# A change to a kernel

A Trainium2 kernel in raw Bass. Each change is traced through the code before it is run; then its result is given, and at the end why.

## The inputs

From the reference program:

~~~python
D_MODEL = 1024
BATCH = 1
SEQ = 256
DEPTH = 2
CTX_LEN = 256
GRID_W = 64
POOL_WIDTH = 512
POOL_WINDOWS = (2, 4, 8, 16)
POOL_GROUPS = len(POOL_WINDOWS)
POOL_GC = POOL_WIDTH // POOL_GROUPS
N_HEADS = 4
HEAD_DIM = 64
V_DIM = 2 * HEAD_DIM
QK_WIDTH = N_HEADS * 2 * HEAD_DIM
ATTN_WIDTH = N_HEADS * V_DIM
MIX_WIDTH = POOL_WIDTH + ATTN_WIDTH
IN_WIDTH = POOL_WIDTH + 2 * QK_WIDTH + ATTN_WIDTH
ROT_AXIS = HEAD_DIM // 2
ROPE_BASE = 10000.0
D_FF = 4 * D_MODEL
Q_BLOCK = 128
N_ADA = 6
EPS = 1e-6
N_EVEN = (DEPTH + 1) // 2
N_ODD = DEPTH // 2
A_HEADS = 8
A_HEAD_DIM = 64
A_WIDTH = A_HEADS * A_HEAD_DIM
MOBA_BLOCK = 256
MOBA_TOPK = 3
Q_CHUNK = 64
ROPE_THETA = 10000.0
B_HEADS = 8
B_HEAD_K = 32
B_HEAD_V = 64
B_KEY_WIDTH = B_HEADS * B_HEAD_K
B_VAL_WIDTH = B_HEADS * B_HEAD_V
GLA_GATE_RANK = 16
GLA_GATE_NORM = 16.0
GLA_CHUNK = 64
MIX_WIDTH_2 = A_WIDTH + B_VAL_WIDTH
EVEN_PROJ = 3 * A_WIDTH + 2 * B_KEY_WIDTH + B_VAL_WIDTH + GLA_GATE_RANK + B_VAL_WIDTH
def setup_inputs(seed=0):
    out = dict(first_inputs(seed))
    for name, value in second_inputs(seed + 1).items():
        if name != "x":
            out[name + "_2"] = value
    return out
def setup_inputs(seed=0):
    import zlib
    import numpy as np
    out = dict(_drawn_inputs(seed))
    spreads = {}
    factors = {'g_mix': 3.302,
     'lam_q2': 2.757,
     'lam_k2': 3.224,
     'g_subln': 4.524,
     'ffn_norm_g_2': 5.909,
     'final_norm_g_2': 22.885,
     'ev_gla_norm_g_2': 3.064,
     'od_b_a_2': 200.0,
     'od_b_x_2': 200.0,
     'od_w_in_2': 26.432,
     'od_conv_w_2': 27.096,
     'od_conv_b_2': 64.0,
     'od_w_a_2': 64.0,
     'od_w_x_2': 64.0,
     'od_lambda_2': 64.0,
     'od_w_out_2': 26.504,
     'ffn_conv_b_2': 3.389}
    for name, (base, spread) in spreads.items():
        noise = np.random.default_rng([zlib.crc32(name.encode()), seed]).standard_normal(out[name].shape)
        drawn = base * np.exp(spread * noise) if base else spread * noise
        out[name] = __import__('jax').numpy.asarray(drawn.astype(out[name].dtype))
    for name, factor in factors.items():
        out[name] = (out[name] * factor).astype(out[name].dtype)
    return out
~~~

## The kernel

This version passes the check below. Parts that the changes do not touch are left out, as marked.

~~~python
import concourse.bass as bass
from concourse import mybir
from contextlib import ExitStack
import math
import numpy as np
F32 = mybir.dt.float32
F32R = mybir.dt.float32r
I32 = mybir.dt.int32
ALU = mybir.AluOpType
ACT = mybir.ActivationFunctionType
AX_X = mybir.AxisListType.X
P = 128
D = 1024
KT = D // P
SEQ = 256
ALLT = 2 * SEQ
EPS = 1e-6
CH = 256
# ... lines 19 to 27 left out
ADA_START, ADA_WIN, ADA_MLP = 8, 12, 3
# ... lines 29 to 46 left out
CST = {"cos": 0, "sin": 256, "cos2": 512, "sin2": 768, "ident": 1024, "ones": 1152, "causal": 1280, "sel": 1408}
C_COLS = 1424
class Steps:
    def __init__(self, eng, sem):
        self.eng, self.sem, self.n, self.loop = eng, sem, 0, None
    def step(self, ins):
        ins.then_inc(self.sem, 1)
        self.n += 1
        return ins
    def join(self):
        self.eng.wait_ge(self.sem, self.n if self.loop is None else self.loop[0] * self.loop[1] + self.n)
# ... lines 58 to 64 left out
def build_program(nc, w_stream, w_ada, x_in, vec_in, cst_in, pool_mats, gla_masks, w_pool, w_gk, w_gk2,
                  out):
    ctx = ExitStack()
    with ctx:
        base = (nc.sbuf_base + 31) // 32 * 32
        top = [base]
        def place(name, shape, dt=F32, at=None):
            size = 4
            for d in shape[1:]:
                size *= d
            if at is None:
                at = top[0]
                top[0] += size
            return nc.alloc_sbuf_tensor_at(name, shape, dt, offset=at)
        x = place("x", [P, KT, ALLT])
        h_hi = place("h_hi", [P, KT, ALLT], F32R)
        h_lo = place("h_lo", [P, KT, ALLT], F32R)
        g_base = top[0]
        g_hi = place("g_hi", [P, KT, ALLT], F32R)
        g_lo = place("g_lo", [P, KT, ALLT], F32R)
        w_raw = place("w_raw", [P, 4, KT * CH])
        w_hi = place("w_hi", [P, 2, KT, CH], F32R)
        w_lo = place("w_lo", [P, 2, KT, CH], F32R)
        r_base = top[0]
        top[0] += 32768
        acc2 = place("acc2", [P, 2, ALLT])
        a_base = top[0]
        sq = place("sq", [P, 2, 2, ALLT])
        diag = place("diag", [P, 4, P])
        rows = place("rows", [P, CH])
        vec = place("vec", [P, V_COLS])
        cst = place("cst", [P, C_COLS])
        wp = place("wp", [P, 2, 4, P])
        c_win = place("c_win", [P, KT, C_ZERO + 32])
        ada = place("ada", [P, 2, 48, 2])
        mod = place("mod", [P, 2, 2, KT, 2])
        small = place("small", [P, 112])
        assert top[0] <= nc.sbuf_usable_end, top[0]
# ... lines 103 to 108 stand in the diff
        u_tok = place("u_tok", [P, 4, 512], at=r_base + 24 * KB)
        h_raw = place("h_raw", [P, 2, ALLT], at=a_base)
        ada_s = place("ada_s", [P, KT * CH], at=a_base)
        relu = place("relu", [P, 2, 2, ALLT], at=r_base + 16 * KB)
        relu2 = place("relu2", [P, 2, ALLT], at=r_base + 24 * KB)
        aq = place("aq", [P, 4, SEQ], at=r_base)
        ak = place("ak", [P, 4, SEQ], at=r_base + 4 * KB)
        av = place("av", [P, 2, 512], at=r_base + 8 * KB)
        bq = place("bq", [P, 2, SEQ], at=r_base + 12 * KB)
        bk = place("bk", [P, 2, SEQ], at=r_base + 14 * KB)
        bv = place("bv", [P, 2, 512], at=r_base + 16 * KB)
        bog = place("bog", [P, 4, SEQ], at=r_base + 20 * KB)
        bcum = place("bcum", [P, 2, SEQ], at=r_base + 24 * KB)
        wgk = place("wgk", [P, KT, 16], at=r_base + 26 * KB)
        wgk2 = place("wgk2", [16, SEQ], at=r_base + 26 * KB + 512)
        wgk_hi = place("wgk_hi", [P, KT, 16], F32R, at=r_base + 28 * KB + 512)
        wgk_lo = place("wgk_lo", [P, KT, 16], F32R, at=r_base + 29 * KB)
        gkT = place("gkT", [16, SEQ], at=r_base + 26 * KB + 1536)
        rot_tmp = place("rot_tmp", [P, 2, SEQ], at=r_base + 30 * KB)
        conv_y = place("conv_y", [P, 2, 2, SEQ], at=r_base)
        gelu_g = place("gelu_g", [P, 2, SEQ], at=r_base + 4 * KB)
        ffn_p = place("ffn_p", [P, 2, SEQ], at=r_base + 6 * KB)
        ffn_s = place("ffn_s", [P, 2, SEQ], at=r_base + 8 * KB)
        gate = place("gate", [P, KT, SEQ], at=r_base)
        od_s = place("od_s", [P, 2, SEQ], at=r_base)
        xr = place("xr", [P, KT, SEQ], at=r_base + 8 * KB)
        rg_r = place("rg_r", [P, KT, SEQ], at=r_base + 16 * KB)
        rg_i = place("rg_i", [P, KT, SEQ], at=r_base + 24 * KB)
# ... lines 137 to 164 left out
        ps = ctx.enter_context(nc.psum_tensor("ps", [P, 8, 512], F32))
        def sem(name):
            return ctx.enter_context(nc.semaphore(name))
        raw_in = [sem(f"raw_in{i}") for i in range(4)]
        hi_ready, lo_ready, gemm_done, psum_free = sem("hi_ready"), sem("lo_ready"), sem("gemm_done"), sem("psum_free")
        half_hi, half_lo, half_used = sem("half_hi"), sem("half_lo"), sem("half_used")
        c_ready, c_zero, col_done, ada_ready = sem("c_ready"), sem("c_zero"), sem("col_done"), sem("ada_ready")
        ada_start_in = [sem(f"ada_start_in{i}") for i in range(ADA_START)]
        ada_win_in = [sem(f"ada_win_in{i}") for i in range(2)]
        ada_mlp_in = [sem(f"ada_mlp_in{i}") for i in range(ADA_MLP)]
        ada_gap_in = [sem(f"ada_gap_in{i}") for i in range(ADA_GAP[0])]
        ada_done, rows_ready = sem("ada_done"), sem("rows_ready")
        vec_in_s, cst_in_s, x_in_s = sem("vec_in"), sem("cst_in"), sem("x_in")
        pool_in, glam_in, gk_in = sem("pool_in"), sem("glam_in"), sem("gk_in")
        lam_prod, lam_sum, lam_exp = sem("lam_prod"), sem("lam_sum"), sem("lam_exp")
        h_ready, g_ready = sem("h_ready"), sem("g_ready")
        sq_done, sq_used, ss_done, std_ready, diag_ready, rbc_ready = (
            sem("sq_done"), sem("sq_used"), sem("ss_done"), sem("std_ready"), sem("diag_ready"), sem("rbc_ready"))
        norm_raw, norm_hi, x_final = sem("norm_raw"), sem("norm_hi"), sem("x_final")
        relu_ready, ghi_ready = sem("relu_ready"), sem("ghi_ready")
        py_done, py_copied, po_done, po_hi, po_lo = (
            sem("py_done"), sem("py_copied"), sem("po_done"), sem("po_hi"), sem("po_lo"))
        scores, nmax, exps, wgt_ready, wgtT_done, wgtT_copied, pv_done = (
# ... lines 188 to 219 left out
        ones, ident, causal = C("ones", P), C("ident", P), C("causal", P)
# ... lines 221 to 231 left out
        rbc, rbc1 = acc2[:, 0, 0:SEQ], acc2[:, 0, SEQ:ALLT]
        cos_r, sin_r = acc2[:, 1, 0:SEQ], acc2[:, 1, SEQ:ALLT]
        def raw_gain(k, t):
            return S2[:, S2_GG + t:S2_GG + t + 1] if NORMS[k][0] == "raw2" else V(NORMS[k][1], t)
        NORMS = [("mod", 0, 0, ALLT), ("mod", 0, 1, ALLT), ("mod", 1, 0, ALLT), ("mod", 1, 1, SEQ),
                 ("raw2", None, None, ALLT), ("raw", "ffn_g0", None, SEQ), ("raw", "mix_g1", None, SEQ),
# ... lines 238 to 244 left out
            MOBA["T", _u], MOBA["V", _u], MOBA["O", _u] = (MOBA["S", _u] + _d for _d in (2, 3, 4))
        def moba_steps(c, end):
            slot = 2 * (c - 6) + 2 + end if c >= 6 else c - 4 if end else None
            return sorted((step for step, at in MOBA.items() if at == slot), key=lambda step: step[1])
        RG_TILES = [slice(0, 4), slice(4, 6), slice(6, 8)]
        block = ctx.enter_context(nc.Block())
# ... lines 251 to 259 stand in the diff
            for n in range(4, 8):
                sp.wait_ge(lo_ready, n - 3)
                sp.dma_start(w_raw[:, n % 4, :], w_stream[n]).then_inc(raw_in[n % 4], 16)
            with sp.Fori(2, N_CHUNKS // 4) as it:
                for r in range(4):
                    sp.wait_ge(lo_ready, it * 4 + (r - 3))
                    sp.dma_start(w_raw[:, r, :], w_stream[bass.ds(it * 4 + r, 1)].rearrange("a p n -> p (a n)"))\
                        .then_inc(raw_in[r], 16)
            for n in range(N_CHUNKS // 4 * 4, N_CHUNKS):
                sp.wait_ge(lo_ready, n - 3)
                sp.dma_start(w_raw[:, n % 4, :], w_stream[n]).then_inc(raw_in[n % 4], 16)
            sp.wait_ge(out_ready, KT)
            sp.dma_start(out, y_out[:, :, :]).then_inc(stored, 16)
            sp.wait_ge(stored, 16)
        @block.gpsimd
        def _(pool):
            pool.memset(sm(S_EPS), EPS).then_inc(eps_set, 1)
# ... lines 277 to 288 stand in the diff
                    pool.wait_ge(oT_done, 4)
                pool.dma_start((ada_r + ada_g)[i][:, :], w_ada[A_GAP1 + i]).then_inc(ada_gap_in[i], 16)
            for i in range(4 * ADA_MLP):
                if i == 2:
                    pool.wait_ge(h_ready, H0["mlp0"] + KT)
                else:
                    pool.wait_ge(ada_done, A_GAP1 + i + 1 if i < 2 else A_MLP + i - 2)
                pool.dma_start((ada_r[0], ada_r[1], ada_s)[i % 3][:, :], w_ada[A_MLP + i]).then_inc(ada_mlp_in[i % 3], 16)
            for i in range(ADA_GAP[1]):
                if i < 2:
                    pool.wait_ge(ada_done, A_MLP + 10 + i)
# ... lines 300 to 316 left out
            def ffn_products(l):
                with pool.Fori(0, 3) as it:
                    for j in range(3):
# ... lines 320 to 324 left out
                        PT(g_lo[:, 2 * j:2 * j + 2, 0:SEQ], ffn_p[:, :, :], g_hi[:, 2 * j:2 * j + 2, 0:SEQ].bitcast(F32),
                           ALU.subtract).then_inc(g_ready, 2)
            ffn_products(0)
            for c in range(4):
                pool.wait_ge(xc_hi, c + 1)
                t = slice(2 * c, 2 * c + 2)
                PT(xr_lo[:, t, :], xr[:, t, :], xr_hi[:, t, :].bitcast(F32), ALU.subtract).then_inc(g_ready, 2)
            ffn_products(1)
        @block.tensor
        def _(pe):
            mm = nc.tensor.matmul
            def same(n):
                return n
            def start_chunk(n, at, free=None):
                pe.wait_ge(half_lo, at(n + 1))
                if n >= 2:
                    pe.wait_ge(psum_free, at(n - 1 if free is None else free))
            def gemm_f(n, hi, lo, cols, ready, at=same, bank=None, free=None, middle=None, late=None):
# ... lines 343 to 345 left out
                for k in range(KT):
                    if k == KT // 2:
                        pe.wait_ge(lo_ready, at(n + 1))
# ... lines 349 to 363 left out
            def gemm_f_pair(n, hi, lo, cols, ready, at=same, free=(None, None), early=KT - 2,
                            middle=None):
                def part(n, ks):
                    s = n % 2
                    for k in ks:
                        if k == KT // 2:
                            pe.wait_ge(lo_ready, at(n + 1))
# ... lines 371 to 386 left out
                for c in range(2):
                    part(n + c, range(early, KT)).then_inc(gemm_done, 1)
            def gemm_1(n, middle, bank):
                start_chunk(n, same)
                pe.wait_ge(lo_ready, n + 1)
                s = n % 2
                for m in range(2):
                    for k in range(KT):
                        o = ps[:, bank, m * SEQ:(m + 1) * SEQ]
                        wh, wl = w_hi[:, s, k, m * P:(m + 1) * P], w_lo[:, s, k, m * P:(m + 1) * P]
                        mm(o, wh, h_hi[:, k, 0:SEQ], start=(k == 0), stop=False)
                        mm(o, wh, h_lo[:, k, 0:SEQ], start=False, stop=False)
                        last = mm(o, wl, h_hi[:, k, 0:SEQ], start=False, stop=(k == KT - 1))
# ... lines 400 to 408 left out
            def gemm_t(n, tiles, ready=None, bank=None, free=None, middle=None):
# ... lines 410 to 414 left out
                for i in range(tiles):
                    o = ps[:, bank + i // 2, (i % 2) * CH:(i % 2 + 1) * CH]
                    t = slice(i * P, (i + 1) * P)
                    for k in range(KT):
                        if i == 0 and k == KT // 2:
                            pe.wait_ge(lo_ready, n + 1)
                        mm(o, h_hi[:, k, t], w_hi[:, s, k, :], start=(k == 0), stop=False)
                        mm(o, h_lo[:, k, t], w_hi[:, s, k, :], start=False, stop=False)
                        last = mm(o, h_hi[:, k, t], w_lo[:, s, k, :], start=False, stop=(k == KT - 1))
# ... lines 424 to 428 left out
            def ada_chunk(i, group, weights, landed, count):
# ... lines 430 to 432 left out
                for k in range(KT):
                    j = k % 4
                    last = mm(ps[32 * j:32 * j + 32, 7, 0:CH], c_win[:, k, C_ZERO - 2 * i:C_ZERO - 2 * i + 32],
                              weights[:, k * CH:(k + 1) * CH], start=(i == 0 and k < 4), stop=True, tile_position=(0, 32 * j),
                              skip_group_check=True)
                last.then_inc(ada_done, 1)
            def ada_columns(group, n, it=None):
                pe.wait_ge(rows_ready, group + 1 if it is None else it + (group + 1))
                pe.wait_ge(ada_ready, group if it is None else it + group)
                for half in range(2):
                    last = mm(ps[:, 6, half * 2 * n:(half + 1) * 2 * n], rows[:, half * P:(half + 1) * P],
                              cst[:, CST["sel"]:CST["sel"] + 2 * n], start=True, stop=True)
                last.then_inc(col_done, 1)
            def norm_sums(k):
# ... lines 447 to 455 stand in the diff
                pe.wait_ge(diag_ready, k + 1)
                mm(ps[:, 5, 0:nt * P], ones, diag[:, 0:nt, :], start=True, stop=True).then_inc(rbc_ready, 1)
            def norm(k):
                norm_sums(k)
                norm_broadcast(k)
            def norm_gap(k, group, gap, sums_at, broadcast_at):
# ... lines 462 to 469 left out
                ada_columns(group, ADA_GAP[gap])
            def norm_inside(k):
                return {"middle": lambda: norm_sums(k), "late": lambda: norm_broadcast(k)}
            def pooling(streams, m0, bank):
                def mix_out(m, g):
# ... lines 475 to 477 left out
                    mm(ps[:, bank + m % 2, 0:SEQ], wp[:, m0 // 8, g, :], pool_y[:, m % 2, :], start=True, stop=True)\
                        .then_inc(po_done, 1)
                todo = [(g, s) for g in range(4) for s in range(streams)]
                for i, (g, s) in enumerate(todo):
# ... lines 482 to 484 left out
                    for t in range(2):
                        last = mm(ps[:, m % 2, 0:SEQ], u_tok[:, 2 * s + t, g * P:(g + 1) * P], pmat[:, t, g, :],
# ... lines 487 to 491 left out
            def attention(units, u0, q0, pool):
                def score(i):
# ... lines 494 to 497 left out
                    for a in range(2):
                        r = slice(64 * a, 64 * a + 64)
                        last = mm(ps[:, 2 + 2 * (u % 3) + a, 0:ALLT - k0], qT[r, hd, qt * P:(qt + 1) * P],
                                  kT[r, hd, k0:ALLT], start=True, stop=True)
                    last.then_inc(scores, 1)
                def transposes(i):
                    u, kb = u0 + i, (ALLT - units[i][2]) // P
# ... lines 505 to 510 left out
                def values(i):
                    qt, hd, k0 = units[i]
                    u, kb = u0 + i, (ALLT - k0) // P
# ... lines 514 to 516 left out
                    for b in range(kb):
                        last = mm(ps[:, 1, hd * P:(hd + 1) * P], wgtT[:, u % 2, b * P:(b + 1) * P],
# ... lines 519 to 539 left out
                return finish
            pe.wait_ge(c_ready, 1)
            for n in range(ADA_START):
                if n == 5:
                    ada_columns(0, 4)
                ada_chunk(n % 4, n // 4, (ada_r + ada_g)[n], ada_start_in[n], 16)
                if n == 1:
# ... lines 547 to 554 stand in the diff
            for l in range(2):
                n0 = N_WIN[l]
                hr = (h_ready, H0[f"win{l}"])
                for c in range(8):
                    n = n0 + c
                    if c < 4:
                        width = ALLT if l == 0 or c >= 2 else SEQ
                        gemm_f(n, h_hi, h_lo, slice(0, width), hr if c == 0 else None)
                    else:
                        gemm_t(n, 4 if l == 0 or c < 6 else 2)
                    if l == 0:
                        if c in (2, 4, 6):
                            ada_columns(1 + c // 2, 4)
# ... lines 568 to 579 left out
                for c in range(4):
                    n = N_WOUT[l] + c
                    gemm_f(n, h_hi, h_lo, slice(0, ALLT if l == 0 else SEQ), None, middle=finish if c == 0 else None)
# ... lines 583 to 586 left out
                width = slice(0, ALLT if l == 0 else SEQ)
                with pe.Fori(0, 4) as it:
# ... lines 589 to 593 left out
                    for c in range(8):
                        n = N_MLP[l] + c
                        if c < 4:
                            gemm_f(n, h_hi, h_lo, width, (h_ready, H0[f"mlp{l}"]) if c == 0 else None, at)
# ... lines 598 to 602 left out
                    if l == 0:
                        ada_columns(6, ADA_MLP, it)
# ... lines 605 to 719 left out
            for w in range(2):
                n = N_RG + w
                pe.wait_ge(lo_ready, n + 1)
# ... lines 723 to 749 left out
        def _(act):
# ... lines 751 to 754 left out
            def split_hi(n, at=same, it=None, per=0, parts=(0, 1)):
                if n >= N_CHUNKS:
                    return
                w = 16 * (n // 4 + 1)
                for part in parts:
                    if part == 0:
                        act.wait_ge(raw_in[n % 4], w if it is None else it * (per * 4) + w)
                    if n >= 2:
                        act.wait_ge((half_used, gemm_done)[part], at(n - 1))
                    k = slice(part * KT // 2, (part + 1) * KT // 2)
                    A(w_hi[:, n % 2, k, :].rearrange("p k n -> p (k n)"), w_raw[:, n % 4, k.start * CH:k.stop * CH], ACT.Copy)\
                        .then_inc((half_hi, hi_ready)[part], 1)
            def squares(k, j, n=None):
                w = NORMS[k][3]
                if n is not None:
                    act.wait_ge(psum_free, n + 1)
                if j == 3:
                    act.wait_ge(sq_used, 3 * k + 1)
                dst = acc2[:, :, 0:w] if j == 0 else sq[:, j % 2, :, 0:w]
                if NORMS[k][0] == "raw2":
                    for i in range(2):
                        A(dst[:, i, 0:SEQ], x[:, 2 * j + i, 0:SEQ], ACT.Square, scale=V("g_final", 2 * j + i))
                    A(dst[:, :, SEQ:ALLT], x[:, 2 * j:2 * j + 2, 0:SEQ], ACT.Square).then_inc(sq_done, 1)
                    return
                A(dst, x[:, 2 * j:2 * j + 2, 0:w], ACT.Square).then_inc(sq_done, 1)
            def raw_hi(k, j):
                if k == 4 and j == 0:
                    act.wait_ge(gg_ready, 1)
                for t in (2 * j, 2 * j + 1):
                    A(h_hi[:, t, 0:SEQ], x[:, t, 0:SEQ], ACT.Copy, scale=raw_gain(k, t)).then_inc(norm_hi, 1)
            def rstd_copy(k):
                act.wait_ge(rbc_ready, k + 1)
                w = NORMS[k][3]
                A(acc2[:, 0, 0:w], ps[:, 5, 0:w], ACT.Copy).then_inc(rbc_copied, 1)
            def norm_root(k):
                w = NORMS[k][3]
                A(sm(S_SQRT), sm(S_EPS), ACT.Sqrt)
                if NORMS[k][0] == "raw2":
                    act.wait_ge(mean2, 1)
                    A(small[:, S_STD:S_STD + 4], S2[:, S2_M:S2_M + 4], ACT.Sqrt).then_inc(std_ready, 1)
                    return
                act.wait_ge(ss_done, k + 1)
                A(small[:, S_STD:S_STD + w // P], ps[:, 4, 0:w // P], ACT.Sqrt, bias=sm(S_EPS), scale=1.0 / D)\
                    .then_inc(std_ready, 1)
# ... lines 799 to 803 left out
            def norm_split(k):
                mode, p1, p2, w = NORMS[k]
                if H_NORM[k] is not None:
                    for t in range(KT):
                        n = KT * H_NORM[k] + t
                        act.wait_ge(norm_raw, n + 1)
                        for s in range(w // SEQ):
                            c = slice(s * SEQ, (s + 1) * SEQ)
                            last = A(h_hi[:, t, c], h_raw[:, t % 2, c], ACT.Identity, bias=ada[:, p1, 24 * p2 + t, s:s + 1])
                        last.then_inc(norm_hi, 1)
            def pooling(streams, m0, l):
                todo = [(g, s) for g in range(4) for s in range(streams)]
                def scaled(m, g, s):
                    act.wait_ge(po_done, m + 1)
                    A(h_hi[:, g, s * SEQ:(s + 1) * SEQ], ps[:, (6, 2)[l] + m % 2, 0:SEQ], ACT.Copy, scale=V(f"s_pool{l}", g))\
                        .then_inc(po_hi, 1)
                for i, (g, s) in enumerate(todo):
                    m = m0 + i
                    act.wait_ge(py_done, m + 1)
                    A(pool_y[:, m % 2, :], ps[:, m % 2, 0:SEQ], ACT.Copy).then_inc(py_copied, 1)
# ... lines 824 to 826 left out
            def attention(units, u0, q0, l):
                def exponentials(i):
                    u, w = u0 + i, ALLT - units[i][2]
# ... lines 830 to 836 left out
                def copyT(i):
                    u, w = u0 + i, ALLT - units[i][2]
                    act.wait_ge(wgtT_done, u + 1)
                    A(wgtT[:, u % 2, 0:w], ps[:, 0, 0:w], ACT.Copy).then_inc(wgtT_copied, 1)
                def copy_o(q):
                    act.wait_ge(pv_done, u0 + 4 * (q - q0 + 1))
                    A(o_raw[:, q - q0, :], ps[:, 1, :], ACT.Copy).then_inc(o_copied, 1)
# ... lines 844 to 848 left out
                def out_hi(q):
                    act.wait_ge(oT_done, q + 1)
                    qt = units[4 * (q - q0)][0]
                    A(h_hi[:, 4:8, qt * P:(qt + 1) * P], ps[:, 2 + q - q0, :].rearrange("p (h t) -> p h t", h=4), ACT.Copy,
# ... lines 853 to 866 left out
                A(sm(S_SQRT), sm(S_EPS), ACT.Sqrt)
                act.wait_ge(oss_ready, q0 + nq)
                A(small[:, S_OSTD:S_OSTD + 4 * nq], small[:, S_OSS:S_OSS + 4 * nq], ACT.Sqrt, bias=sm(S_EPS), scale=1.0 / P)\
                    .then_inc(ostd_ready, 1)
                for q in range(nq):
                    out_hi(q0 + q)
            act.wait_ge(vec_in_s, 16)
# ... lines 874 to 889 stand in the diff
                if l == 0:
                    attention([(qt, hd, 0 if qt < 2 else SEQ) for qt in range(4) for hd in range(4)], 0, 0, l)
                else:
                    attention([(qt, hd, 0) for qt in range(2) for hd in range(4)], 16, 4, l)
                for c in range(4):
                    n = N_WOUT[l] + c
                    split_hi(n + 2, parts=(0,))
                    if c < 3:
                        split_hi(n + 2, parts=(1,))
                    squares(2 * l + 1, c, n)
                norm(2 * l + 1, lambda: split_hi(N_MLP[l] + 1, parts=(1,)))
                w = ALLT if l == 0 else SEQ
                per = 8
                def quarter(it, q):
                    def at(n):
                        return n + per * q if it is None else it * per + n
                    for c in range(8):
                        n = N_MLP[l] + c
                        def split(parts):
                            if it is None:
                                split_hi(n + 2 + per * q, parts=parts)
                            else:
                                split_hi(n + 2, at, it, per, parts)
# ... lines 913 to 922 left out
                        if it is None and c >= 4:
                            squares(2 * l + 2, c - 4, n + per * q)
# ... lines 925 to 929 left out
                if l == 0:
                    norm(2, lambda: split_hi(X_AT[2] + 1, parts=(1,)))
            split_hi(X_AT[4] + 1, parts=(1,))
            norm_root(4)
            def moba(step, u):
# ... lines 935 to 942 left out
                elif step == "T":
# ... lines 944 to 946 left out
                    A(a_pT[:, 0:qt + 1, :, :].rearrange("p k h t -> p k (h t)"), ps[:, B:B + qt + 1, :], ACT.Copy)\
# ... lines 948 to 960 left out
            A(wgk_hi[:, :, :], wgk[:, :, :], ACT.Copy).then_inc(wgk_hi_ready, 1)
# ... lines 962 to 991 left out
            for t in range(2):
                act.wait_ge(b_rawr, t + 1)
                A(h_hi[:, 4:8, SEQ + t * P:SEQ + (t + 1) * P], b_raw[:, :, :], ACT.Copy).then_inc(b_hi, 1)
# ... lines 995 to 1000 left out
            def ffn(l):
# ... lines 1002 to 1004 left out
                for third in range(3):
# ... lines 1006 to 1009 left out
                    def product_hi(j):
                        act.wait_ge(prod_ready, pair0 + j + 1)
                        A(g_hi[:, 2 * j:2 * j + 2, 0:SEQ], ffn_p[:, :, :], ACT.Copy).then_inc(prod_hi, 1)
# ... lines 1013 to 1043 left out
            for c in range(4):
# ... lines 1045 to 1055 left out
                A(xr_hi[:, 2 * c:2 * c + 2, :], xr[:, 2 * c:2 * c + 2, :], ACT.Copy).then_inc(xc_hi, 1)
# ... lines 1057 to 1075 left out
            for half in range(2):
                act.wait_ge(rg_s, half + 1)
# ... lines 1078 to 1083 left out
            def y_hi(i):
                act.wait_ge(rg_y, i + 1)
                A(xr_hi[:, RG_TILES[i], :], rg_r[:, RG_TILES[i], :], ACT.Copy).then_inc(rg_yhi, 1)
# ... lines 1087 to 1105 left out
        def _(dve):
            TT, TS, STT, CP = nc.vector.tensor_tensor, nc.vector.tensor_scalar, nc.vector.scalar_tensor_tensor, nc.vector.tensor_copy
# ... lines 1108 to 1110 left out
            def split_lo(n, at=same, parts=(0, 1)):
                if n >= N_CHUNKS:
                    return
                for part in parts:
                    dve.wait_ge((half_hi, hi_ready)[part], at(n + 1))
                    k = slice(part * KT // 2, (part + 1) * KT // 2)
                    TT(w_lo[:, n % 2, k, :].rearrange("p k n -> p (k n)"), w_raw[:, n % 4, k.start * CH:k.stop * CH],
                       w_hi[:, n % 2, k, :].rearrange("p k n -> p (k n)").bitcast(F32), ALU.subtract)\
                        .then_inc((half_lo, lo_ready)[part], 1)
            def add_squares(k, j):
                if j == 3:
                    return
                w = NORMS[k][3]
                dve.wait_ge(sq_done, 4 * k + j + 1)
                if j == 2:
                    dve.wait_ge(sq_used, 3 * k + 1)
                TT(acc2[:, :, 0:w], acc2[:, :, 0:w], sq[:, j % 2, :, 0:w], ALU.add).then_inc(sq_used, 1)
                if j == 2:
                    dve.wait_ge(sq_used, 3 * k + 2)
                    TT(acc2[:, 0, 0:w], acc2[:, 0, 0:w], acc2[:, 1, 0:w], ALU.add).then_inc(sq_used, 1)
            def norm_diagonal(k):
                nt = NORMS[k][3] // P
                dve.wait_ge(std_ready, k + 1)
                own.step(nc.vector.reciprocal(small[:, S_RS:S_RS + nt], small[:, S_STD:S_STD + nt]))
                own.join()
                TT(diag[:, 0:nt, :], bc(ident, nt), bcl(small[:, S_RS:S_RS + nt], P), ALU.mult).then_inc(diag_ready, 1)
            def raw_lo(k, j):
                for t in (2 * j, 2 * j + 1):
                    dve.wait_ge(norm_hi, KT * H_NORM[k] + t + 1)
                    STT(h_lo[:, t, 0:SEQ], x[:, t, 0:SEQ], raw_gain(k, t), h_hi[:, t, 0:SEQ].bitcast(F32), ALU.mult, ALU.subtract)\
                        .then_inc(h_ready, 1)
# ... lines 1142 to 1146 left out
            def norm_apply(k, rows_at=None, rows_done=None):
                mode, p1, p2, w = NORMS[k]
                dve.wait_ge(rbc_ready, k + 1)
                if mode == "out":
                    for t in range(KT):
                        STT(y_out[:, t, 0:w], x[:, t, 0:w], V(p1, t), ps[:, 5, 0:w], ALU.mult, ALU.mult).then_inc(out_ready, 1)
                    return
                h0 = KT * H_NORM[k]
                def lo(t):
                    dve.wait_ge(norm_hi, h0 + t + 1)
                    for s in range(w // SEQ):
                        c = slice(s * SEQ, (s + 1) * SEQ)
                        last = STT(h_lo[:, t, c], h_raw[:, t % 2, c], ada[:, p1, 24 * p2 + t, s:s + 1],
                                   h_hi[:, t, c].bitcast(F32), ALU.add, ALU.subtract)
                    last.then_inc(h_ready, 1)
                for t in range(KT):
                    if t == rows_at:
                        ada_rows(rows_done)
                    if t >= 2:
                        dve.wait_ge(h_ready, h0 + t - 1)
                    for s in range(w // SEQ):
                        c = slice(s * SEQ, (s + 1) * SEQ)
                        last = STT(h_raw[:, t % 2, c], x[:, t, c], mod[:, p1, p2, t, s:s + 1], ps[:, 5, c], ALU.mult,
                                   ALU.mult)
                    last.then_inc(norm_raw, 1)
                    if t:
                        lo(t - 1)
                lo(KT - 1)
            def ada_rows(done):
                dve.wait_ge(ada_done, done)
                CP(rows[:, :], ps[:, 7, 0:CH]).then_inc(rows_ready, 1)
            def ada_columns(l, group, n, tile0, it=None, part=None):
                dve.wait_ge(col_done, group + 1 if it is None else it + (group + 1))
                dst = ada[:, l, tile0:tile0 + 2 * n, :] if it is None else ada[:, l, bass.ds(it * 2 * n + tile0, 2 * n), :]
                b0 = VEC[f"b_ada{l}"] + tile0
                bias = vec[:, b0:b0 + 2 * n] if it is None else vec[:, bass.ds(it * 2 * n + b0, 2 * n)]
                if part is None:
                    src = ps[:, 6, 0:4 * n].rearrange("p (h i s) -> p h i s", h=2, i=n)
                else:
                    src = ps[:, 6, 0:8 * n].rearrange("p (h q i s) -> p h q i s", h=2, q=2, i=n)[:, :, part, :, :]
                for half in range(2):
                    d = dst.rearrange("p (i h) s -> p h i s", h=2)[:, half, :, :]
                    b = bias.rearrange("p (i h) -> p h i", h=2)[:, half, :]
                    last = TT(d, src[:, half, :, :], bcl(b, 2), ALU.add)
                if part != 0:
                    last.then_inc(ada_ready, 1)
# ... lines 1193 to 1211 left out
            def pooling(streams, m0, l):
                todo = [(g, s) for g in range(4) for s in range(streams)]
                for i, (g, s) in enumerate(todo):
# ... lines 1215 to 1217 left out
                    STT(h_lo[:, g, c], ps[:, (6, 2)[l] + m % 2, 0:SEQ], V(f"s_pool{l}", g), h_hi[:, g, c].bitcast(F32),
                        ALU.mult, ALU.subtract).then_inc(po_lo, 1)
            def attention(units, u0, q0, l):
                def maxima(i):
# ... lines 1222 to 1226 left out
                    TS(small[:, c:c + 2], small[:, c:c + 2], -0.125, None, ALU.mult).then_inc(nmax, 1)
                def weights(i):
# ... lines 1229 to 1233 left out
                    own.join()
# ... lines 1235 to 1237 left out
                    own.step(TS(wgt[:, u % 2, 0:w], prob[:, u % 2, 0, 0:w], sm(S_R), None, ALU.mult))
                    own.join()
                    STT(wgt[:, u % 2, 0:w], prob[:, u % 2, 1, 0:w], sm(S_R + 1), wgt[:, u % 2, 0:w], ALU.mult, ALU.add)\
                        .then_inc(wgt_ready, 1)
                def o_sums(q):
                    dve.wait_ge(osq_ready, q + 1)
                    c = S_OSS + 4 * (q - q0)
                    nc.vector.tensor_reduce(small[:, c:c + 4], o_sq[:, :].rearrange("p (h d) -> p h d", h=4), AX_X, ALU.add)\
# ... lines 1246 to 1252 left out
                def out_lo(q):
                    dve.wait_ge(ohi_ready, q + 1)
                    qt = units[4 * (q - q0)][0]
                    t = slice(qt * P, (qt + 1) * P)
                    STT(h_lo[:, 4:8, t], ps[:, 2 + q - q0, :].rearrange("p (h t) -> p h t", h=4), sm(S_GS + l),
                        h_hi[:, 4:8, t].bitcast(F32), ALU.mult, ALU.subtract).then_inc(olo_ready, 1)
# ... lines 1259 to 1271 left out
                own.join()
# ... lines 1273 to 1277 left out
            def gated(n, tile0, l, part, at=same):
                dve.wait_ge(gemm_done, at(n + 1))
                for m in range(2):
                    for s in range(2 - l):
                        c = slice(s * SEQ, (s + 1) * SEQ)
                        t = tile0 + m
                        last = STT(x[:, t, c], ps[:, tile0 % 4 + m, c], ada[:, l, part + t, s:s + 1], x[:, t, c],
                                   ALU.mult, ALU.add)
                last.then_inc(psum_free, 1)
            def added(n, tile0, at=same):
                dve.wait_ge(gemm_done, at(n + 1))
                t = slice(tile0, tile0 + 2)
                TT(x[:, t, 0:SEQ], ps[:, 2 * (n % 2):2 * (n % 2) + 2, 0:SEQ], x[:, t, 0:SEQ], ALU.add).then_inc(psum_free, 1)
            dve.wait_ge(vec_in_s, 16)
            for l in range(2):
# ... lines 1293 to 1319 stand in the diff
                    n = N_WIN[l] + c
                    b = 2 * (n % 2)
                    split_lo(n + 2, parts=(0,))
                    dve.wait_ge(gemm_done, n + 1)
                    if c < 4:
                        dst = (qT, kT)[c // 2]
                        rope(dst, c % 2, b, cos, sin, rope_tmp, ALLT if l == 0 or c >= 2 else SEQ).then_inc(psum_free, 1)
                        rope_add(dst, c % 2, rope_tmp, n)
                    else:
                        dst = (v_tok, u_tok)[c // 2 - 2]
                        nt = 4 if l == 0 or c < 6 else 2
                        CP(dst[:, 0:nt, (c % 2) * CH:(c % 2 + 1) * CH],
                           ps[:, b:b + nt // 2, :].rearrange("p b (t n) -> p (b t) n", t=2)).then_inc(psum_free, 1)
                    split_lo(n + 2, parts=(1,))
                    if l == 0:
                        if c in (2, 4, 6):
                            ada_columns(0, 1 + c // 2, 4, 8 + 4 * c)
                        if c % 2 and c < 6:
                            ada_rows(ADA_START + 2 * (c + 1))
# ... lines 1339 to 1343 left out
                for c in range(4):
                    n = N_WOUT[l] + c
                    split_lo(n + 2, parts=(0,))
                    gated(n, 2 * c, l, 16)
                    if c < 3:
                        split_lo(n + 2, parts=(1,))
                    if c:
                        add_squares(2 * l + 1, c)
                def mlp_gain():
                    own.step(ada_mod(l, 1))
                    split_lo(N_MLP[l] + 1, parts=(1,))
                    own.join()
                if l == 0:
                    norm(1, mlp_gain, rows_at=2, rows_done=A_MLP)
                    ada_columns(0, 5, 4, 40, part=0)
                    ada_columns(1, 5, 4, 0, part=1)
                else:
                    norm(3, mlp_gain, rows_at=0, rows_done=A_GAP3 + ADA_GAP[2])
                    ada_columns(1, 11, 4, 40)
                w = ALLT if l == 0 else SEQ
                per = 8
                def quarter(it, q):
                    def at(n):
                        return n + per * q if it is None else it * per + n
                    for c in range(8):
                        n = N_MLP[l] + c
                        m = n + 2 if it is not None else n + 2 + per * q
                        split_lo(m, at if it is not None else same, (0,))
                        if c < 4:
# ... lines 1373 to 1381 left out
                            TT(g_lo[:, 2 * c:2 * c + 2, 0:w], relu2[:, :, 0:w], g_hi[:, 2 * c:2 * c + 2, 0:w].bitcast(F32),
                               ALU.subtract).then_inc(g_ready, 2)
# ... lines 1384 to 1418 left out
            TS(S2[:, S2_M:S2_M + 2], S2[:, S2_M:S2_M + 2], 1.0 / D, EPS, ALU.mult, ALU.add).then_inc(mean2, 1)
# ... lines 1420 to 1423 left out
            def moba(step, u):
# ... lines 1425 to 1445 left out
                elif step == "O":
                    dve.wait_ge(m_hi, u + 1)
                    TT(h_lo[:, 2 * hh:2 * hh + 2, t], ps[:, B + 2, SEQ:2 * SEQ].rearrange("p (i t) -> p i t", i=2),
                       h_hi[:, 2 * hh:2 * hh + 2, t].bitcast(F32), ALU.subtract).then_inc(m_lo, 1)
            def difference(lv):
                half = 1 << (lv - 1)
# ... lines 1452 to 1463 left out
            TT(wgk_lo[:, :, :], wgk[:, :, :], wgk_hi[:, :, :].bitcast(F32), ALU.subtract).then_inc(wgk_lo_ready, 1)
# ... lines 1465 to 1537 left out
            for t in range(2):
                dve.wait_ge(b_sqr, t + 1)
                nc.vector.tensor_reduce(small[:, S_OSS:S_OSS + 8], b_sq[:, :].rearrange("p (h d) -> p h d", h=8), AX_X,
                                        ALU.add).then_inc(b_ssr, 1)
# ... lines 1542 to 1548 left out
            for t in range(2):
# ... lines 1550 to 1557 left out
                TT(h_lo[:, 4:8, c], b_raw[:, :, :], h_hi[:, 4:8, c].bitcast(F32), ALU.subtract).then_inc(b_lo, 1)
# ... lines 1559 to 1633 left out
            TS(S2[:, 16:24], p_, -8.0, None, ALU.mult).then_inc(lam_c, 1)
# ... lines 1635 to 1663 left out
            def decay(half):
                t = slice(4 * half, 4 * half + 4)
                dve.wait_ge(rg_exp, half + 1)
                own.step(TT(rg_r[:, t, :], rg_a[:, t, :], rg_a[:, t, :], ALU.mult))
                own.join()
                STT(rg_t[:, t, :], rg_r[:, t, :], 1.0, rg_t[:, t, :], ALU.add, ALU.mult).then_inc(rg_s, 1)
            def recurrence_input(half):
                t = slice(4 * half, 4 * half + 4)
                dve.wait_ge(rg_sqrt, half + 1)
# ... lines 1673 to 1682 left out
            def y_lo(i):
                dve.wait_ge(rg_yhi, i + 1)
                t = RG_TILES[i]
                TT(xr_lo[:, t, :], rg_r[:, t, :], xr_hi[:, t, :].bitcast(F32), ALU.subtract).then_inc(rg_ylo, t.stop - t.start)
# ... lines 1687 to 1768 left out
    parts = []
# ... lines 1770 to 1839 left out
~~~

## The check

Each version is built for the chip and then run in the instruction-level simulator with its race detector on. The run must end, and the outputs must be finite and agree with the reference within bounds. A version can fail by a data race, a semaphore race, a deadlock, NaN or inf, wrong values, a read of memory that it has not written, or a refusal by the build. The simulator fills memory that was never written with NaN and refuses most reads of bytes that still belong to an earlier tile.

## Change 1, to the kernel above

~~~diff
--- before.py
+++ after.py
@@ -103,6 +103,7 @@
         KB = 1024
         ada_r = [place(f"ada_r{i}", [P, KT * CH], at=r_base + 8 * i * KB) for i in range(4)]
         ada_g = [place(f"ada_g{i}", [P, KT * CH], at=g_base + 8 * i * KB) for i in range(4)]
+        xn = place("xn", [P, KT, ALLT], at=r_base)
         qT = place("qT", [P, 4, ALLT], at=r_base)
         kT = place("kT", [P, 4, ALLT], at=r_base + 8 * KB)
         v_tok = place("v_tok", [P, 4, 512], at=r_base + 16 * KB)
@@ -251,9 +252,10 @@
         @block.sync
         def _(sp):
             sp.dma_start(vec[:, :], vec_in).then_inc(vec_in_s, 16)
+            for half in range(2):
+                t = slice(4 * half, 4 * half + 4)
+                sp.dma_start(x[:, t, :], x_in[:, t, :]).then_inc(x_in_s, 16)
             for i in range(ADA_START):
-                if i == 4:
-                    sp.dma_start(x[:, :, :], x_in).then_inc(x_in_s, 16)
                 sp.dma_start((ada_r + ada_g)[i][:, :], w_ada[i]).then_inc(ada_start_in[i], 16)
             for r in range(4):
                 sp.dma_start(w_raw[:, r, :], w_stream[r]).then_inc(raw_in[r], 16)
@@ -277,12 +279,19 @@
             pool.memset(c_win[:, :, :], 0.0).then_inc(c_zero, 1)
             pool.dma_start(cst[:, :], cst_in).then_inc(cst_in_s, 16)
             for i in range(ADA_WIN):
-                pool.wait_ge(ada_done, ADA_START + i - 1 if i >= 2 else 5 + i)
+                pool.wait_ge(ada_done, ADA_START + i - 1 if i >= 2 else ADA_START)
                 pool.dma_start(ada_g[i % 2][:, :], w_ada[ADA_START + i]).then_inc(ada_win_in[i % 2], 16)
                 if i == 1:
-                    pool.wait_ge(ada_done, ADA_START)
                     pool.dma_start(wp[:, :, :, :], w_pool).then_inc(pool_in, 16)
                     pool.dma_start(pmat[:, :, :, :], pool_mats).then_inc(pool_in, 16)
+                    for part in range(2):
+                        pool.wait_ge((half_hi, hi_ready)[part], 2)
+                        pool.wait_ge((half_lo, lo_ready)[part], 1)
+                        k = slice(part * KT // 2, (part + 1) * KT // 2)
+                        nc.gpsimd.tensor_tensor(w_lo[:, 1, k, :].rearrange("p k n -> p (k n)"),
+                                                w_raw[:, 1, k.start * CH:k.stop * CH],
+                                                w_hi[:, 1, k, :].rearrange("p k n -> p (k n)").bitcast(F32), ALU.subtract)\
+                            .then_inc((half_lo, lo_ready)[part], 1)
             pool.wait_ge(pv_done, 16)
             for i in range(ADA_GAP[0]):
                 if i == 6:
@@ -447,9 +456,11 @@
                 nt = NORMS[k][3] // P
                 pe.wait_ge(sq_used, 3 * k + 3)
                 pe.wait_ge(sq_done, 4 * k + 4)
+                parts = (acc2[:, 0], sq[:, 1, 0], sq[:, 1, 1])[:3 if k else 1]
                 for j in range(nt):
-                    for i, part in enumerate((acc2[:, 0], sq[:, 1, 0], sq[:, 1, 1])):
-                        last = mm(ps[:, 4, j:j + 1], part[:, j * P:(j + 1) * P], ones[:, 0:1], start=(i == 0), stop=(i == 2))
+                    for i, part in enumerate(parts):
+                        last = mm(ps[:, 4, j:j + 1], part[:, j * P:(j + 1) * P], ones[:, 0:1], start=(i == 0),
+                                  stop=(i == len(parts) - 1))
                 last.then_inc(ss_done, 1)
             def norm_broadcast(k):
                 nt = NORMS[k][3] // P
@@ -547,8 +558,8 @@
                     pe.wait_ge(cst_in_s, 16)
                     pe.wait_ge(lam_prod, 1)
                     mm(ps[:, 0, 0:4], ones, small[:, S_LAMP:S_LAMP + 4], start=True, stop=True).then_inc(lam_sum, 1)
-                if n == 6:
                     norm_sums(0)
+                if n == 2:
                     norm_broadcast(0)
             ada_columns(1, 4)
             pe.wait_ge(lam_exp, 1)
@@ -874,16 +885,20 @@
             act.wait_ge(eps_set, 1)
             act.wait_ge(c_zero, 1)
             A(c_win[:, :, C_ZERO:C_ZERO + 2], V("c", 0, 16).rearrange("p (k s) -> p k s", s=2), ACT.Silu).then_inc(c_ready, 1)
+            for j in range(4):
+                act.wait_ge(x_in_s, 16 * (j // 2 + 1))
+                squares(0, j)
+            norm_root(0)
             act.wait_ge(lam_sum, 1)
             A(sm(S_LE, 4), ps[:, 0, 0:4], ACT.Exp).then_inc(lam_exp, 1)
-            act.wait_ge(x_in_s, 16)
-            for j in range(4):
-                squares(0, j)
-            norm_root(0)
             split_hi(0)
-            split_hi(1, parts=(0,))
-            norm_split(0)
-            split_hi(1, parts=(1,))
+            for t in range(KT):
+                act.wait_ge(norm_raw, t + 1)
+                A(h_hi[:, t, :], h_raw[:, t % 2, :], ACT.Copy).then_inc(norm_hi, 1)
+                if t == 1:
+                    split_hi(1, parts=(0,))
+                if t == 4:
+                    split_hi(1, parts=(1,))
             for l in range(2):
                 for n in range(N_WIN[l], N_WIN[l] + 8):
                     split_hi(n + 2)
@@ -1293,27 +1308,57 @@
                 last = TT(small[:, S_LAMP + 2 * l:S_LAMP + 2 * l + 2], V(f"lam{l}", 0, 2), V(f"lam{l}", 2, 2), ALU.mult)
             last.then_inc(lam_prod, 1)
             TT(S2[:, S2_GG:S2_GG + KT], V("g_final", 0, KT), V("mix_g0", 0, KT), ALU.mult).then_inc(gg_ready, 1)
+            dve.wait_ge(sq_done, 2)
+            TT(acc2[:, :, :], acc2[:, :, :], sq[:, 1, :, :], ALU.add).then_inc(sq_used, 1)
+            for j in (2, 3):
+                dve.wait_ge(sq_done, j + 1)
+                if j == 2:
+                    dve.wait_ge(sq_used, 1)
+                else:
+                    own.join()
+                last = TT(acc2[:, :, :], acc2[:, :, :], sq[:, j % 2, :, :], ALU.add)
+                if j == 2:
+                    own.step(last)
+            last.then_inc(sq_used, 1)
+            dve.wait_ge(sq_used, 2)
+            TT(acc2[:, 0, :], acc2[:, 0, :], acc2[:, 1, :], ALU.add).then_inc(sq_used, 1)
+            dve.wait_ge(cst_in_s, 16)
+            norm_diagonal(0)
+            dve.wait_ge(rbc_ready, 1)
+            dve.wait_ge(ada_done, 2)
+            for t in range(KT):
+                if t == 2:
+                    ada_rows(4)
+                own.step(TT(xn[:, t, :], x[:, t, :], ps[:, 5, :], ALU.mult))
+            ada_columns(0, 0, 4, 0)
             dve.wait_ge(lam_exp, 1)
             for l in range(2):
                 own.step(TT(sm(S_NLAM + l), sm(S_LE + 2 * l + 1), sm(S_LE + 2 * l), ALU.subtract))
                 own.step(TS(sm(S_GS + l), V(f"g_sub{l}"), 1.0 - LAM_INIT[l], None, ALU.mult))
                 own.join()
                 own.step(TS(sm(S_NLAM + l), sm(S_NLAM + l), -LAM_INIT[l], None, ALU.add))
-            ada_rows(4)
-            ada_columns(0, 0, 4, 0)
-            add_squares(0, 1)
-            add_squares(0, 2)
-            dve.wait_ge(cst_in_s, 16)
-            norm_diagonal(0)
             ada_rows(8)
             split_lo(0, parts=(0,))
             ada_columns(0, 1, 4, 8)
             dve.wait_ge(ada_ready, 2)
             own.step(ada_mod(0, 0))
             own.join()
-            norm_apply(0)
-            split_lo(0, parts=(1,))
-            split_lo(1)
+            def first_lo(t):
+                dve.wait_ge(norm_hi, t + 1)
+                TT(h_lo[:, t, :], h_raw[:, t % 2, :], h_hi[:, t, :].bitcast(F32), ALU.subtract).then_inc(h_ready, 1)
+            for t in range(KT):
+                if t >= 2:
+                    dve.wait_ge(h_ready, t - 1)
+                for s in range(2):
+                    c = slice(s * SEQ, (s + 1) * SEQ)
+                    last = TS(h_raw[:, t % 2, c], xn[:, t, c], mod[:, 0, 0, t, s:s + 1], ada[:, 0, t, s:s + 1], ALU.mult, ALU.add)
+                last.then_inc(norm_raw, 1)
+                if t:
+                    first_lo(t - 1)
+                if t == 4:
+                    split_lo(0, parts=(1,))
+            first_lo(KT - 1)
+            dve.wait_ge(lo_ready, 2)
             for l in range(2):
                 cos, sin = C("cos"), C("sin")
                 for c in range(8):
~~~

### Trace

1. The diff, hunk by hunk.
- Allocation: new `xn` [P,8,512] at `r_base`, over `ada_r[0]` and `ada_r[1]`, later `qT` and `kT`.
- Sync: `x` now arrives first, in two DMAs that both increment `x_in_s`, ahead of the `ada_start` loads.
- Pool: the first window loads wait for `ada_done` 8, and Pool computes `w_lo` of chunk 1, incrementing `half_lo` and `lo_ready`.
- PE: `norm_sums` takes one part for k=0, written to bank 4. The norm-0 sums move to n==1 and the broadcast (bank 5) to n==2.
- ACT: squares come earlier with waits on `x_in_s` of 16 and 32. `h_hi` is a plain Copy, and the `split_hi(1)` halves are placed at t==1 and t==4.
- DVE: norm 0 is written out: sums in `acc2`, then `xn`, `h_raw`, `first_lo`, and a wait for `lo_ready` 2.

2. Memory of `xn`. It holds 8·512·4 = 16 KiB, and each `ada_r` slot is 8·256·4 = 8 KiB, so slots 0 and 1 are covered. Could `xn` be written while PE still reads a slot? DVE waits `dve.wait_ge(ada_done, 2)`, so chunks 0 and 1 are consumed, and PE needs their loads to consume them. Every byte of `xn` is written for t=0..7 as own steps. `own.join()` after `ada_mod(0, 0)` waits for all of them before the TS reads. `qT` is written only after `gemm_done`, which follows `h_ready` 8. Closed for the printed users.

3. The square sums. ACT: j=0 writes `acc2`, j=1 `sq[:,1]`, j=2 `sq[:,0]`; j=3 writes `sq[:,1]` after `sq_used` 1. DVE: after `sq_done` 2 the first TT reads `sq[:,1]` and gives `sq_used` 1. The j=2 TT waits for `sq_done` 3 and `sq_used` 1, then is an own step. The j=3 TT waits for `sq_done` 4 and `own.join()`, and gives 2. The final fold waits for 2 and gives 3. PE waits for `sq_used` 3 and `sq_done` 4. The total of 3 matches the old count, so `3 * k + ...` at k=1 holds. With j=3 folded in already, the single part `acc2[:, 0]` is the full sum; start and stop are both true at i=0. Values agree.

4. Is there a cycle around PE n==1? PE emits `lam_sum`, then waits for the sums. ACT's squares and DVE's adds need neither `lam_sum` nor later PE work. `norm_root(0)` gets `ss_done`; DVE's `norm_diagonal(0)` gets `std_ready` and gives `diag_ready`, and PE broadcasts at n==2. DVE then goes on to `ada_rows(4)`, reached at t==2, needing `ada_done` 4; PE supplies that at n=3. PE's column step at n==5 needs `rows_ready` 1, which this gives. `ada_columns(0, 0, 4, 0)` waits for `col_done` 1, so the next `ada_rows(8)` cannot overwrite `rows` early. The unprinted waits in `ada_chunk` aside, no cycle appears.

5. Norm values. `h_raw` becomes x·rbc·mod + shift, with `mod[:, 0, 0, t]` and `ada[:, 0, t]`, the operands that the old path used with p1=p2=0. `h_hi` is its rounded copy and `first_lo` the remainder. Reuse of `h_raw[:, t % 2]`: at t=2 the wait is `h_ready` 1, meaning `first_lo(0)` has finished, which itself waited `norm_hi` 1; at t=7 it is 6, meaning `first_lo(5)`. Eight increments each reach `norm_raw`, `norm_hi` and `h_ready`. `h_raw` lies over `sq[:,0]`, whose last reader is the j=2 add, long ordered. The TS has two fp32 pointer scalars, so they share a dtype as required. Closed.

6. Pool's split of chunk 1. Could two engines' increments of `half_lo` or `lo_ready` cross? Part 0 waits for `half_hi` 2 and `half_lo` 1 (DVE's chunk 0), then makes 2. Part 1 waits for `hi_ready` 2 and `lo_ready` 1, then makes 2. DVE's next increments come after `dve.wait_ge(lo_ready, 2)`, so chunk 2 makes 3. ACT's halves of chunk 1 come at t==1 and t==4 and need no Pool action. DVE's `split_lo(0, parts=(1,))` at t==4 needs only `hi_ready` 1. Sync refills `w_raw` slot 1 for n=5 after `lo_ready` 2, when Pool has read it. All operands are SBUF, which GpSimd may access. The window loads before this wait for `ada_done` 8, stronger than before for the slots.

7. The arrival of `x`. Sync runs `sp.dma_start(x[:, t, :], x_in[:, t, :]).then_inc(x_in_s, 16)` for half 0 (tiles 0..3) and half 1 (tiles 4..7), with no wait between. ACT runs `act.wait_ge(x_in_s, 16 * (j // 2 + 1))`: 16 for j=0 and 1, 32 for j=2 and 3. Which increments can meet the 16? The Trainium skill's DMA page says a DMA's 16 is made of single increments from SDMA engines that finish independently, that completion is not FIFO per issuing engine, and that two in-flight DMAs on one semaphore can let the lower wait pass before the first has landed. With, say, 10 engines of half 0 and 6 of half 1 finished, the count is 16 while partitions of tiles 0..3 are missing.

8. Does anything else order that wait? Before `squares(0, 0)` ACT has only the waits for `vec_in_s`, `eps_set` and `c_zero`; these concern other DMAs or memsets. `c_ready` is ACT's own product. Nothing makes Sync hold back half 1 until half 0 is in. The old code had one DMA and one wait at 16, so this ambiguity is new. The kernel's neighbouring streams give each in-flight load its own semaphore: `ada_start_in` has eight, `raw_in` four. The wait at 32 is sound, so later readers of `x` through `sq_done` 4 are ordered; the waits for j=0 and 1 are not.

9. Ranking. Sums, buffers, banks and the Pool handover close in steps 2 to 6. The wait of 16 on `x_in_s`, with two unordered DMAs feeding it, is the first printed fault, and it is met at the first square. It exists on every schedule as an ambiguous wait, with a read of `x` behind it as its consequence. The forecast is that the race detector reports a semaphore race there.

Verdict before the run: it fails with a semaphore race (chance of passing: 10 in 100).

### Result

The version failed with a semaphore race.

~~~text
SemaphoreRace: Activation (I-9456) waits for semaphore $140 x_in >= 16, which can be met by SP (I-141) (incremented it to 16) and also by SP (I-142) (incremented it to 32): on hardware the wait may pass after either.
~~~

## Trying a fix

Steps 7 and 8 found this fault. I-141 and I-142 are the two unordered half loads of `x` on Sync, and the Activation wait is the `x_in_s` wait of 16. The repair orders half 1 behind half 0's full count; a Sync wait does so without another semaphore.

~~~diff
--- before.py
+++ after.py
@@ -255,4 +255,6 @@
             for half in range(2):
                 t = slice(4 * half, 4 * half + 4)
+                if half:
+                    sp.wait_ge(x_in_s, 16)
                 sp.dma_start(x[:, t, :], x_in[:, t, :]).then_inc(x_in_s, 16)
             for i in range(ADA_START):
~~~

Only half 0 can now supply the first 16, and half 1's increments are ordered after the ones counted by the Activation wait. The wait for 32 still needs both. Sync waits only for its own unconditional load, so no cycle arises, and no semaphore or memory is added. The remaining risk is a second fault hidden by this early one, most likely in the shared `half_lo` and `lo_ready` handover between Pool and DVE; the printed waits order it. Chance of passing: 80 in 100.

The patched version passed the check.

The pass confirms that a full first count before the second load clears the race; the patched version was not run on a chip. It cures the fault but adds more order than needed: the two halves are no longer in flight together, and Sync also issues every later load, `ada_start` included, behind half 0's landing. Giving each half its own semaphore, at the `x_in_s` line, the DMA and ACT's wait, would keep the overlap. The Pool handover was not tested alone.

## Why change 1 failed

The message shows the deciding rule at work, and the Trainium skill's page on DMA gives its ground, that two loads in flight on one semaphore can fill a lower count together: a lower count on a shared semaphore shows the first load landed only if the second load's increments are ordered after those counted, or after the wait. Before the change one DMA of all of `x` fed the semaphore, so its 16 was unambiguous. A chip would be exposed too: by that page the squares could read part of tiles 0 to 3 before it lands. No run shows a stale read.

The trace in hindsight. The forecast was right, and steps 7 and 8 decided it; both hold. Step 9 overstates in saying that banks closed in steps 2 to 6: only step 1 names banks 4 and 5, and no step examines an overlap on them. Step 4 set the unprinted waits in `ada_chunk` aside. The patched version passed with the same sums, `xn`, Pool split and PE order, so the simulator raised nothing against the places that steps 2 to 6 closed.

To carry over. When one load is split into several DMAs that are in flight together, check whether any wait asks for less than the sum of all their increments on a shared semaphore. Such a wait does not show that the first piece has landed, unless the increments that it leaves out are ordered after the wait or after those that it counts.
